# A change to a kernel

A Trainium2 kernel in raw Bass. Each change is traced through the code before it is run; then its result is given, and at the end why.

## The inputs

From the reference program:

~~~python
D_MODEL = 1024
BATCH = 1
SEQ = 1024
DEPTH = 2
DEC_BATCH = 8
DEC_SEQ = 1
PAST_LEN = 8192
PAGE_SIZE = 128
D_MIX = D_MODEL
S5_WIDTH = D_MIX // 4
S5_GROUP = 16
S5_GROUPS = S5_WIDTH // S5_GROUP
S5_STATE = 64
S5_DT_MIN = 1e-3
S5_DT_MAX = 1e-1
MLA_HEADS = 8
MLA_NOPE = 64
MLA_ROPE = 32
MLA_V = 64
MLA_WIDTH = MLA_HEADS * MLA_V
MLA_Q_LORA = D_MODEL // 4
MLA_KV_LORA = D_MODEL // 8
MLA_SCALE = (MLA_NOPE + MLA_ROPE) ** -0.5
ROPE_THETA = 10000.0
GLA_HEADS = 4
GLA_WIDTH = D_MIX - S5_WIDTH - MLA_WIDTH
GLA_DV = GLA_WIDTH // GLA_HEADS
GLA_DK = GLA_DV // 2
GLA_GATE_RANK = 16
GLA_GATE_NORM = 16.0
GLA_CHUNK = 64
D_FF = 11 * D_MODEL // 4
CONV_W = 3
QBLOCK = 128
RMS_EPS = 1e-6
NEG_INF = -1e30
IN_SPLITS = (S5_WIDTH, MLA_Q_LORA, MLA_KV_LORA, MLA_ROPE, GLA_HEADS * GLA_DK, GLA_HEADS * GLA_DK, GLA_WIDTH, GLA_GATE_RANK, GLA_WIDTH)
D_IN = sum(IN_SPLITS)
kernel_name = 'hymba_style_s5_mla_gla_convglu_step'
~~~

The reference program's inputs, by name, type and shape:

~~~text
x_prompt: float32 [1, 1024, 1024]
x_sample: float32 [8, 1, 1024]
cache_mla_ckv: float32 [2, 640, 128, 128]
cache_mla_krope: float32 [2, 640, 128, 32]
page_table: int32 [8, 64]
state_s5: float32 [2, 8, 16, 64, 2]
state_gla: float32 [2, 8, 4, 32, 64]
state_ffn_conv: float32 [2, 8, 2, 2816]
norm_mix_g: float32 [2, 1024]
w_in: float32 [2, 1024, 1456]
s5_a_re: float32 [2, 16, 64]
s5_a_im: float32 [2, 16, 64]
s5_log_dt: float32 [2, 16]
s5_b_re: float32 [2, 16, 64, 16]
s5_b_im: float32 [2, 16, 64, 16]
s5_c_re: float32 [2, 16, 16, 64]
s5_c_im: float32 [2, 16, 16, 64]
s5_d: float32 [2, 256]
s5_w_glu: float32 [2, 256, 256]
s5_b_glu: float32 [2, 256]
mla_q_norm_g: float32 [2, 256]
mla_w_qb: float32 [2, 256, 768]
mla_kv_norm_g: float32 [2, 128]
mla_w_uk: float32 [2, 128, 8, 64]
mla_w_uv: float32 [2, 128, 8, 64]
gla_w_gate: float32 [2, 16, 128]
gla_b_gate: float32 [2, 128]
gla_norm_g: float32 [2, 256]
w_out: float32 [2, 1024, 1024]
norm_ffn_g: float32 [2, 1024]
w_ffn_in: float32 [2, 1024, 5632]
ffn_conv_w: float32 [2, 3, 2816]
ffn_conv_b: float32 [2, 2816]
w_ffn_out: float32 [2, 2816, 1024]
norm_final_g: float32 [1024]
~~~

## The kernel

This version passes the check below. Parts that the changes do not touch are left out, as marked.

~~~python
import math
import concourse.bass as bass
from concourse import mybir
F32 = mybir.dt.float32
F32R = mybir.dt.float32r
I32 = mybir.dt.int32
U32 = mybir.dt.uint32
ALU = mybir.AluOpType
ACT = mybir.ActivationFunctionType
AX = mybir.AxisListType.X
P = 128
D_MODEL = 1024
SEQ = 1024
DEPTH = 2
SAMPLES = 8
PAST_LEN = 8192
PAGE = 128
TOKENS = SEQ + SAMPLES
# ... lines 19 to 24 left out
HEADS, NOPE, ROPE, V_DIM, LATENT, Q_LORA = 8, 64, 32, 64, 128, 256
MLA_SCALE = (NOPE + ROPE) ** -0.5
GLA_HEADS, GLA_DK, GLA_DV, GLA_RANK, GLA_CHUNK = 4, 32, 64, 16, 64
GLA_NORM = 16.0
D_FF = 2816
FT = D_FF // P
# ... lines 31 to 33 left out
KEYS_ROW = 8
QW = P + SAMPLES
KEYS_GROUP = 4
GATHERS = PAST_LEN // (P * KEYS_ROW)
GROUPS = PAST_LEN // (P * KEYS_GROUP)
# ... lines 39 to 49 left out
class Steps:
    def __init__(self, eng, sem, base=0):
        self.eng, self.sem, self.base, self.n = eng, sem, base, 0
    def link(self, ins):
        self.n += 1
        ins.then_inc(self.sem, 1)
        self.eng.wait_ge(self.sem, self.base + self.n)
# ... lines 57 to 59 left out
class Trunk:
    def __init__(self, nc, I, O, scratch):
        self.nc, self.I, self.O, self.scratch = nc, I, O, scratch
# ... lines 63 to 67 left out
        self.big = sb("big", [P, FT * TOKENS])
        self.wring = sb("wring", [P, 3 * D_FF])
        at = lambda name, shape, word, dt=F32R: nc.alloc_sbuf_tensor_at(name, shape, dt, offset=base + 4 * word)
# ... lines 71 to 83 left out
        self.kH = two("kH", [P, 512], (wring_at + 1344, wring_at + 2368))
        self.kL = two("kL", [P, 512], (wring_at + 1856, big_at + 21040))
        self.qpart = at("qpart", [P, SAMPLES * QW + 64], big_at + 21552)
        assert tail + 6 * D_MODEL <= KT * TOKENS + FT * TOKENS + 3 * D_FF
        self.cst = sb("cst", [P, CONST_COLS])
        self.rstd = sb("rstd", [P, TOKENS])
        self.s5par = sb("s5par", [P, 40, S5_GROUPS])
# ... lines 91 to 93 left out
        self.idx_f = sb("idx_f", [P, GATHERS, SAMPLES])
        self.idx_i = sb("idx_i", [P, GATHERS, SAMPLES], I32)
        self.idx_cur = sb("idx_cur", [P, 2, SAMPLES], I32)
        self.small = sb("small", [P, 64])
        self.ps = nc.alloc_psum_tensor("ps", [P, 8, 512], F32)
    def sb(self, name, shape, dt=F32):
        return self.nc.alloc_sbuf_tensor(name, shape, dt)
    def sem(self, name):
        s = self.nc.alloc_semaphore(name)
        self.sems.append(s)
        return s
# ... lines 105 to 108 left out
    def C(self, name, w=None):
        a, n = CONST_AT[name]
        return self.cst[:, a:a + (w or n)]
# ... lines 112 to 120 left out
        last = None
# ... lines 122 to 129 left out
        last = None
        for k, (wh, wl, xh, xl) in enumerate(terms):
# ... lines 132 to 143 left out
        nc, I, ps, xT, big, vec, cst, idx_f = self.nc, self.I, self.ps, self.xT, self.big, self.vec, self.cst, self.idx_f
        ident = self.C("ident", P)
# ... lines 146 to 199 left out
                dve.tensor_scalar(idx_f[:, :, :].rearrange("p g b -> p b g"), page, float(ROWS_PAGE), self.C("row"), ALU.mult, ALU.add).then_inc(z_dve, 1)
    def project(self):
        nc, ps, xT, hc, rstd, wring, s5par = self.nc, self.ps, self.xT, self.hc, self.rstd, self.wring, self.s5par
        L, T, V, C = self.of_layer, self.T, self.V, self.C
# ... lines 204 to 223 left out
        slot = lambda m: wring[:, (m % 4) * D_MODEL:(m % 4 + 1) * D_MODEL].rearrange("p (k c) -> p k c", k=KT)
        w_in = L("w_in").rearrange("(k p) n -> p k n", p=P)
        ones, ident = C("ones"), C("ident", P)
# ... lines 227 to 234 left out
        big = self.big
# ... lines 236 to 405 left out
    def s5(self):
        nc, ps, hc, big = self.nc, self.ps, self.hc, self.big
        L, T, V, C, W, par = self.of_layer, self.T, self.V, self.C, self.W, self.par
        ident, half_swap = C("ident", P), C("half_swap")
# ... lines 410 to 444 left out
        H = [W(2048 + i * 16 * HW, 16 * HW).rearrange("p (g k) -> p g k", g=16) for i in range(2)]
# ... lines 446 to 631 left out
    def gla(self):
        nc, ps, hc, big = self.nc, self.ps, self.hc, self.big
        L, T, V, C, W = self.of_layer, self.T, self.V, self.C, self.W
        ident, gmask, hblock = C("ident", P), C("gla_mask"), C("head_block")
# ... lines 636 to 663 left out
        at = [0]
        def take(n):
            at[0] += n
            return W(at[0] - n, n)
# ... lines 668 to 671 left out
        S = [take(256) for _ in range(RING)]
        um = take(256)
        osb = [take(256) for _ in range(2)]
        sq = take(256)
        st = take(8)
# ... lines 677 to 679 left out
        qs = take(64)
# ... lines 681 to 798 left out
                def spread(n):
                    if n >= 2:
                        act.wait_ge(c_o, n - 1)
                    t = n * P
                    for h in range(GLA_HEADS):
                        act.activation(qe4[n % 2][32 * h:32 * h + 32, h, :], qe[32 * h:32 * h + 32, t:t + P], ACT.Copy)
                    act.activation(qpad[n % 2][:, 0, 0:64], qe[:, t:t + 64], ACT.Copy)
                    act.activation(qpad[n % 2][:, 1, 64:128], qe[:, t + 64:t + 128], ACT.Copy).then_inc(c_pad, 1)
# ... lines 807 to 857 left out
                def back(n):
                    w = P if n < NB else SAMPLES
                    dve.wait_ge(c_o, n + 1)
                    if n >= 2:
                        dve.wait_ge(c_ot, n - 1)
                    o, o4 = osb[n % 2][0:w], osb[n % 2][0:w].rearrange("p (h v) -> p h v", h=4)
                    s.link(dve.tensor_copy(o, ps[0:w, 4 + n % 2, 0:256]))
                    s.link(TT(sq[0:w], o, o, ALU.mult))
                    s.link(dve.tensor_reduce(st[0:w, 0:4], sq[0:w].rearrange("p (h v) -> p h v", h=4), AX, ALU.add))
                    TS(st[0:w, 0:4], st[0:w, 0:4], 1.0 / GLA_DV, EPS, ALU.mult, ALU.add).then_inc(c_var, 1)
                    dve.wait_ge(c_sd, n + 1)
                    s.link(dve.reciprocal(st[0:w, 0:4], st[0:w, 0:4]))
                    TT(o4, o4, st[0:w, 0:4].unsqueeze(2).to_broadcast([w, 4, 64]), ALU.mult).then_inc(c_on, 1)
# ... lines 871 to 887 left out
    def mla_prompt(self):
        nc, ps, hc, rstd, big = self.nc, self.ps, self.hc, self.rstd, self.big
        L, T, V, C, W = self.of_layer, self.T, self.V, self.C, self.W
        ident, ones, swap, causal = C("ident", P), C("ones"), C("rope_swap"), C("causal")
# ... lines 892 to 919 left out
        at = [1344]
        def take(n):
            at[0] += n
            return W(at[0] - n, n)
        wqn, wqr, wuk = ([take(n) for _ in range(2)] for n in (256, 256, P))
        wqn, wqr = ([w.rearrange("p (k c) -> p k c", k=2) for w in ws] for ws in (wqn, wqr))
        wuv = take(HEADS * V_DIM)
# ... lines 927 to 929 left out
        st = W(256, 16)
        self.qs = qs = W(1024, 64).rearrange("p (b h) -> p b h", b=8)
        self.qr = qr = W(1088, 64).rearrange("p (b h) -> p b h", b=8)
        self.ckv_s, self.kpe_s, self.ct_s = W(1184, 8), self.wring[0:ROPE, 1192:1200], self.wring[0:8, 1200:1328]
# ... lines 934 to 937 left out
        keys = [[T(0), T(1)], [T(12), T(13)]]
        query = [[T(14), T(15)], [T(20), T(21)]]
        prob, pT = [T(16), T(17)], [T(18), T(19)]
# ... lines 941 to 972 left out
        with nc.Block() as block:
# ... lines 974 to 1008 left out
            def _(pe):
# ... lines 1010 to 1062 left out
                def scores(u):
                    p, z, q = units[u]
                    if u % NV == 0:
                        drained(pe, step_of[p, 6])
                        drained(pe, step_of[p, 9])
                        pe.wait_ge(d_kp, 4)
                    if u >= 2:
                        pe.wait_ge(e_p, u - 1)
                    n = (q + 1) * P
                    for c in range(0, n, 512):
                        w = min(512, n - c)
                        last = pe.matmul(ps[:, 2 * (u % 2) + c // 512, 0:w], query[p % 2][z][0:KQ, q * P:(q + 1) * P],
                                         keys[p % 2][z][0:KQ, c:c + w], start=True, stop=True)
                    last.then_inc(e_s, 1)
                def transposes(u):
                    p, z, q = units[u]
                    pe.wait_ge(e_p, u + 1)
                    for g in range(banks_of[u]):
                        at = first_bank[u] + g
                        if at >= 2:
                            pe.wait_ge(e_te, at - 1)
                        for kb in range(4 * g, min(4 * g + 4, q + 1)):
                            last = pe.transpose(ps[:, 4 + at % 2, (kb % 4) * P:(kb % 4 + 1) * P], prob[u % 2][:, kb * P:(kb + 1) * P], ident)
                        last.then_inc(e_t, 1)
                def values(u):
                    p, z, q = units[u]
                    pe.wait_ge(e_te, first_bank[u + 1])
                    if u >= 1:
                        pe.wait_ge(e_oe, u)
                    h = 2 * p + z
                    for kb in range(q + 1):
                        last = pe.matmul(ps[:, 6, 0:V_DIM], pT[u % 2][:, kb * P:(kb + 1) * P], vt[:, kb, h * V_DIM:(h + 1) * V_DIM],
                                         start=(kb == 0), stop=(kb == q))
                    last.then_inc(e_o, 1)
# ... lines 1097 to 1126 left out
            def _(act):
# ... lines 1128 to 1159 left out
                def exponentials(u):
                    p, z, q = units[u]
                    act.wait_ge(e_nb, u + 1)
                    if u >= 2:
                        act.wait_ge(e_t, first_bank[u - 1])
                    n = (q + 1) * P
                    act.activation(prob[u % 2][:, 0:n], ps[:, 2 * (u % 2):2 * (u % 2) + 2, :].rearrange("p b n -> p (b n)")[:, 0:n],
                                   ACT.Exp, bias=st[:, u % 2:u % 2 + 1], scale=MLA_SCALE,
                                   accum_out=st[:, 2 + u % 2:3 + u % 2]).then_inc(e_p, 1)
                def output(u):
                    p, z, q = units[u]
                    act.wait_ge(e_r, u + 1)
                    act.wait_ge(e_o, u + 1)
                    act.activation(otok[p % 2][:, q, z * V_DIM:(z + 1) * V_DIM], ps[:, 6, 0:V_DIM], ACT.Copy,
                                   scale=st[:, 4 + u % 2:5 + u % 2]).then_inc(e_oe, 1)
# ... lines 1175 to 1196 left out
            def _(dve):
                TT, TS, STT = dve.tensor_tensor, dve.tensor_scalar, dve.scalar_tensor_tensor
# ... lines 1199 to 1213 left out
                for m in range(2):
                    STT(T(9 + m), T(9 + m), V(V_QN + m), rstd[:, :], ALU.mult, ALU.mult).then_inc(d_n, 1)
                def drain(p, j):
# ... lines 1217 to 1222 left out
                    elif j < 10:
# ... lines 1224 to 1226 left out
                        if j < 6:
                            dve.sem_inc(e_xd, 1)
                        else:
                            for z in range(2):
                                rows = slice(ROPE * z, ROPE * z + ROPE)
                                last = TT(query[w][z][NOPE:KQ, :], cosq[rows], sinq[rows], ALU.add)
                            last.then_inc(e_xd, 1)
                            dve.wait_ge(e_xd, kinds[:k + 1].count("D"))
                            for z in range(2):
                                h = 2 * p + z
                                for i in range(4):
                                    dve.tensor_copy(qr[32 * i:32 * i + 32, :, h:h + 1], query[w][z][NOPE:KQ, SEQ:TOKENS].unsqueeze(2))
                    else:
                        for z in range(2):
                            h = 2 * p + z
                            last = dve.tensor_copy(qs[:, :, h:h + 1], ps[:, bank, z * SAMPLES:(z + 1) * SAMPLES].unsqueeze(2))
                        last.then_inc(e_xd, 1)
                def maxima(u):
                    p, z, q = units[u]
                    n = (q + 1) * P
                    dve.wait_ge(e_s, u + 1)
                    two = ps[:, 2 * (u % 2):2 * (u % 2) + 2, :].rearrange("p b n -> p (b n)")
                    s.link(TT(two[:, n - P:n], two[:, n - P:n], causal, ALU.add))
                    s.link(dve.reduce_max(st[:, 6 + u % 2:7 + u % 2], two[:, 0:n], AX))
                    if u >= 2:
                        dve.wait_ge(e_p, u - 1)
                    TS(st[:, u % 2:u % 2 + 1], st[:, 6 + u % 2:7 + u % 2], -MLA_SCALE, None, ALU.mult).then_inc(e_nb, 1)
                def reciprocals(u):
# ... lines 1255 to 1257 left out
                    dve.reciprocal(st[:, 4 + u % 2:5 + u % 2], st[:, 2 + u % 2:3 + u % 2]).then_inc(e_r, 1)
                def copies(u):
                    p, z, q = units[u]
                    for g in range(banks_of[u]):
                        at = first_bank[u] + g
                        w = (min(4 * g + 4, q + 1) - 4 * g) * P
                        dve.wait_ge(e_t, at + 1)
                        if u >= 2:
                            dve.wait_ge(e_o, u - 1)
                        dve.tensor_copy(pT[u % 2][:, 4 * g * P:4 * g * P + w], ps[:, 4 + at % 2, 0:w]).then_inc(e_te, 1)
                for j in (0, 4, 5, 6, 10):
                    drain(0, j)
                maxima(0)
                maxima(1)
                for t in range(1, QT, 2):
                    dve.wait_ge(e_vm, t + 1)
                    dve.tensor_copy(vt[:, t, :], ps[:, 5, :]).then_inc(e_vd, 1)
                dve.wait_ge(d_out, 64)
                for u in range(NU):
                    p, v = u // NV, u % NV
                    copies(u)
                    reciprocals(u)
                    if u + 2 < NU:
                        maxima(u + 2)
                    if 2 <= v < 2 + NS and p + 1 < PAIRS and STEPS[v - 2] == "D":
                        drain(p + 1, v - 2)
# ... lines 1284 to 1290 stand in the diff
        f_sd = self.sem("f_sd")
        f_q = self.sem("f_q")
# ... lines 1293 to 1354 stand in the diff
                sp.dma_start(wuv, L("mla_w_uv").rearrange("l h n -> l (h n)")).then_inc(f_wuv, 16)
            @block.gpsimd
# ... lines 1357 to 1580 stand in the diff
                    dve.tensor_copy(hc[rows, 2:6, SEQ:TOKENS], v[rows, :, z, :])
    def project_out(self):
        nc, xT, hc, sH, sL = self.nc, self.xT, self.hc, self.streamH, self.streamL
        o_w = self.sem("o_w")
        o_wh = self.sem("o_wh")
        o_wl = self.sem("o_wl")
        o_h = self.sem("o_h")
        o_l = self.sem("o_l")
        o_mm = self.sem("o_mm")
        o_ev = self.sem("o_ev")
        w_out = self.of_layer("w_out").rearrange("(k p) n -> p k n", p=P)
        raw = self.stream_raw[:, :, :].rearrange("p k n -> p (k n)")
        raw = [raw[:, m * D_MODEL:(m + 1) * D_MODEL] for m in range(KT)]
        wH, wL = self.downH, self.downL
        with nc.Block() as block:
            @block.sync
            def _(sp):
                for m in range(KT):
                    sp.dma_start(raw[m].rearrange("p (k c) -> p k c", k=KT), w_out[:, :, m * P:(m + 1) * P]).then_inc(o_w, 16)
# ... lines 1600 to 1612 left out
            def _(act):
                def weights(m):
# ... lines 1615 to 1617 left out
                    act.activation(wH[m % 2][:, :], raw[m], ACT.Copy).then_inc(o_wh, 1)
# ... lines 1619 to 1625 left out
            def _(dve):
                def weights(m):
                    dve.wait_ge(o_wh, m + 1)
                    dve.tensor_tensor(wL[m % 2][:, :], raw[m], wH[m % 2][:, :], ALU.subtract).then_inc(o_wl, 1)
                for k in range(KT):
                    dve.wait_ge(o_h, k + 1)
                    dve.tensor_tensor(sL[:, k, :], hc[:, k, :], sH[:, k, :], ALU.subtract).then_inc(o_l, 1)
                    if k < 2:
                        weights(k)
                for m in range(KT):
# ... lines 1636 to 1638 left out
                    dve.tensor_tensor(n3(xT[:, m, :]), n3(xT[:, m, :]), self.psn(3 * (m % 2)), ALU.add).then_inc(o_ev, 1)
    def ffn(self):
        nc, ps, xT, hc, rstd = self.nc, self.ps, self.xT, self.hc, self.rstd
        L, V, C, vec = self.of_layer, self.V, self.C, self.vec
        ident, ones = C("ident", P), C("ones")
# ... lines 1644 to 1673 left out
        raw = [work[:, i * D_MODEL:(i + 1) * D_MODEL].rearrange("p (k c) -> p k c", k=KT) for i in range(2)]
# ... lines 1675 to 1686 left out
        LINKS = 4
# ... lines 1688 to 1704 left out
        with nc.Block() as block:
# ... lines 1706 to 1827 left out
            def _(dve):
                TT, TS, STT = dve.tensor_tensor, dve.tensor_scalar, dve.scalar_tensor_tensor
# ... lines 1830 to 1850 left out
                def up(i, parity):
                    for t in range(2):
                        f = 2 * i + t
                        last = last_pair(i) and t == 1
                        st = Steps(dve, g_dve, f * LINKS + 1)
# ... lines 1856 to 1891 left out
    def final(self):
        nc, ps, xT, hc, big, rstd = self.nc, self.ps, self.xT, self.hc, self.big, self.rstd
        C, V = self.C, self.V
        ident, ones = C("ident", P), C("ones")
# ... lines 1896 to 1985 left out
    half = ROPE // 2
# ... lines 1987 to 1992 left out
def kernel(**inputs):
# ... lines 1994 to 1999 left out
    I = {n: nc.dram_tensor(f"in_{n}", a.shape, mybir.dt.from_np(a.dtype), kind="ExternalInput").ap() for n, a in arrays.items()}
# ... lines 2001 to 2008 left out
~~~

## The check

Each version is built for the chip and then run in the instruction-level simulator with its race detector on. The run must end, and the outputs must be finite and agree with the reference within bounds. A version can fail by a data race, a semaphore race, a deadlock, NaN or inf, wrong values, a read of memory that it has not written, or a refusal by the build. The simulator fills memory that was never written with NaN and refuses most reads of bytes that still belong to an earlier tile.

## Change 1, to the kernel above

~~~diff
--- before.py
+++ after.py
@@ -1284,7 +1284,7 @@
     def mla_sample(self):
         nc, ps, hc, big = self.nc, self.ps, self.hc, self.big
         L, T, V, C, W = self.of_layer, self.T, self.V, self.C, self.W
-        ident = C("ident", P)
+        ident, ones = C("ident", P), C("ones")
         f_zero = self.sem("f_zero")
         f_wuv = self.sem("f_wuv")
         f_self = self.sem("f_self")
@@ -1293,62 +1293,72 @@
         f_k = [[self.sem(f"f_k{s}_{b}") for b in range(SAMPLES)] for s in range(2)]
         f_idx = self.sem("f_idx")
         f_kt = self.sem("f_kt")
-        f_kh = self.sem("f_kh")
-        f_kte = self.sem("f_kte")
-        f_ls = self.sem("f_ls")
-        f_sa = self.sem("f_sa")
-        f_rl = self.sem("f_rl")
+        f_ke = [self.sem(f"f_ke{i}") for i in range(2)]
         f_rt = self.sem("f_rt")
         f_rte = self.sem("f_rte")
+        f_rs = self.sem("f_rs")
         f_s = self.sem("f_s")
         f_sc = self.sem("f_sc")
+        f_mt = self.sem("f_mt")
+        f_mx = self.sem("f_mx")
+        f_sb = self.sem("f_sb")
+        f_dg = self.sem("f_dg")
         f_nm = self.sem("f_nm")
         f_p = self.sem("f_p")
-        f_pt = self.sem("f_pt")
-        f_pte = self.sem("f_pte")
-        f_pv = self.sem("f_pv")
+        f_v = self.sem("f_v")
+        f_oe = self.sem("f_oe")
+        f_ob = self.sem("f_ob")
         f_oc = self.sem("f_oc")
+        f_me = self.sem("f_me")
+        f_md = self.sem("f_md")
         f_end = self.sem("f_end")
         f_dve = self.sem("f_dve")
-        at = {"big": 0, "wring": 2880}
-        def take(n, where="big"):
+        at = {"big": 0, "wring": 1344}
+        def take(n, where="wring"):
             a = at[where]
             at[where] = a + n
-            assert at[where] <= {"big": 21040, "wring": 3 * D_FF}[where]
+            assert at[where] <= {"big": FT * TOKENS, "wring": 3 * D_FF}[where]
             return (big if where == "big" else self.wring)[:, a:a + n]
-        BW = SAMPLES * SAMPLES + SAMPLES
-        KB = [[take(KEYS_ROW * LATENT) for _ in range(SAMPLES)] for _ in range(2)]
-        RB = [take(SAMPLES * KEYS_ROW * ROPE, w).rearrange("p (b x) -> p b x", b=SAMPLES) for w in ("big", "wring")]
-        kH, kL, qpart = self.kH, self.kL, self.qpart[:, :]
-        low = take(512)[0:64]
-        score = [self.rstd[0:64, i * 512:(i + 1) * 512] for i in range(2)]
-        rord = take(512).rearrange("p (j b c) -> p j b c", j=KEYS_GROUP, c=ROPE)
-        rtb = take(2 * 512)
-        pTp = take(KEYS_GROUP * SAMPLES * BW, "wring").rearrange("p (j x) -> p j x", j=KEYS_GROUP)
-        qrp = take(2 * P).rearrange("p (h x) -> p h x", h=2)
-        prob = [take(512, "wring")[0:64] for _ in range(2)]
+        KB = [[take(KEYS_ROW * LATENT, "big") for _ in range(SAMPLES)] for _ in range(2)]
+        RB = [take(SAMPLES * KEYS_ROW * ROPE, "big").rearrange("p (b x) -> p b x", b=SAMPLES) for _ in range(2)]
+        KBUFS, KBANKS = 4, 3
+        KT_ = [take(512, "big") for _ in range(KBUFS)]
+        rtb = [take(2 * 512) for _ in range(2)]
+        qrb = take(SAMPLES * 32)
+        raw = [take(256) for _ in range(2)]
+        pT = [take(256) for _ in range(2)]
+        diag = [take(P) for _ in range(2)]
+        osb = [take(P) for _ in range(2)]
+        acc = [take(P + 1) for _ in range(2)]
+        selT = take(256)[0:64]
+        sel = take(P).rearrange("p (s r) -> p s r", s=2)
+        selw = take(P).rearrange("p (s r) -> p s r", s=2)
+        selfw = take(64)[0:64]
+        mine = take(P + 1)[0:64]
         out = take(P)[0:64]
-        wuv = self.s5par[:, :, :].rearrange("p a b -> p (a b)")[:, 0:HEADS * V_DIM]
         oT = take(64)
         px = take(8)[0:64]
         pxT = take(64)[0:8]
-        st = take(16)[0:64]
-        m = [st[:, 0:1], st[:, 1:2]]
-        nm = [st[:, 2:3], st[:, 3:4]]
-        alpha = [st[:, 4:5], st[:, 5:6]]
-        rs = [st[:, 6:7], st[:, 7:8]]
-        lsum, mx = st[:, 8:9], st[:, 9:10]
-        own = lambda t, b: t[:, b * 64:b * 64 + 64]
-        qhigh = qpart[:, 0:SAMPLES * QW].rearrange("p (b x) -> p b x", b=SAMPLES)[:, :, 0:SAMPLES]
-        qlow = qpart[:, 64:64 + SAMPLES * QW].rearrange("p (b x) -> p b x", b=SAMPLES)[:, :, 0:SAMPLES]
-        KBANKS = 3
-        last_use = (7, 8, 6)
-        GR = GROUPS
-        TURNS = GR // 4 - 1
-        def place(i, n):
-            return 4 * i + n, n % 2, n // 2 % 2, n % 2, i + n // 4
+        row = take(64)[0:1]
+        rowx = take(256)[0:1]
+        st = take(32)
+        wuv = self.s5par[:, :, :].rearrange("p a b -> p (a b)")[:, 0:HEADS * V_DIM]
+        m = [[st[:, 2 * z + i:2 * z + i + 1] for i in range(2)] for z in range(2)]
+        nb = [st[:, 4 + i:5 + i] for i in range(2)]
+        alpha = [st[:, 6 + i:7 + i] for i in range(2)]
+        mx = st[:, 8:9]
+        wl, nbl = [st[:, 10 + z:11 + z] for z in range(2)], [st[:, 12 + z:13 + z] for z in range(2)]
+        mine_max, mine_nb, mine_w, total = (st[0:64, 14 + i:15 + i] for i in range(4))
+        q_of = lambda b: self.qs[:, b, :]
+        GR = 2 * GATHERS
         ckv_rows = self.I["cache_mla_ckv"].rearrange("l n (q s) c -> (l n q) (s c)", s=KEYS_ROW)
         krope_rows = self.I["cache_mla_krope"].rearrange("l n (q s) c -> (l n q) (s c)", s=KEYS_ROW)
+        def place(g):
+            n, z = g // 2, g % 2
+            return n % 2, n // 2, [4 * z + i for i in range(4)]
+        def lanes(c, i, j=None):
+            a = c * P + i * 32
+            return slice(a, a + 32) if j is None else slice(a + 8 * j, a + 8 * j + 8)
         with nc.Block() as block:
             @block.sync
             def _(sp):
@@ -1357,224 +1367,290 @@
             def _(pool):
                 pool.tensor_copy(self.idx_i[:, :, :], self.idx_f[:, :, :]).then_inc(f_idx, 1)
                 pool.wait_ge(f_idx, 1)
-                pool.tensor_scalar(self.idx_f[:, :, :], self.idx_f[:, :, :], float(ckv_rows.shape[0] // DEPTH), None, ALU.add)
-                def gather(n, slot, first):
-                    if not first:
-                        pool.wait_ge(f_sc, 2 * n - 2)
-                    pool.tensor_copy(self.idx_cur[:, slot, :].unsqueeze(1), self.idx_i[:, bass.ds(n, 1), :]).then_inc(f_idx, 1)
-                    pool.wait_ge(f_idx, n + 2)
+                for n in range(GATHERS):
+                    slot = n % 2
                     for b in range(SAMPLES):
-                        if not first:
-                            used = pool.to_reg(16 * (n - 1) + (b + 1))
-                            pool.wait_ge(f_idx, 1)
-                            pool.wait_ge(f_pv, used)
-                        at = bass.IndirectOffsetOnAxis(self.idx_cur[:, slot, b:b + 1].bitcast(U32), 0)
+                        if n >= 2:
+                            g = 2 * (n - 2) + b // 4
+                            pool.wait_ge(f_v, 4 * g + b % 4 + 1)
+                        at = bass.IndirectOffsetOnAxis(self.idx_i[:, n, b:b + 1].bitcast(U32), 0)
                         pool.indirect_dma_start(KB[slot][b], None, ckv_rows, at).then_inc(f_k[slot][b], 16)
                         pool.indirect_dma_start(RB[slot][:, b, :], None, krope_rows, at).then_inc(f_k[slot][b], 16)
-                gather(0, 0, True)
-                gather(1, 1, True)
-                with pool.Fori(0, GATHERS // 2 - 1) as i:
-                    gather(2 * i + 2, 0, False)
-                    gather(2 * i + 3, 1, False)
+                pool.tensor_scalar(self.idx_f[:, :, :], self.idx_f[:, :, :], float(ckv_rows.shape[0] // DEPTH), None, ALU.add)
             @block.tensor
             def _(pe):
+                def rotary(g, r):
+                    slot, turn, samples = place(g)
+                    for b in samples[2 * r:2 * r + 2]:
+                        pe.wait_ge(f_k[slot][b], 32 * turn + 32)
+                    if g or r:
+                        pe.wait_ge(f_rte, 2 * g + r)
+                    for x in range(4):
+                        b, c = samples[2 * r + x // 2], x % 2
+                        last = pe.transpose(ps[:, 3, x * P:(x + 1) * P], RB[slot][:, b, c * P:(c + 1) * P], ident)
+                    last.then_inc(f_rt, 1)
+                def latent(g, q):
+                    slot, turn, samples = place(g)
+                    b, c, at = samples[q // 2], q % 2, 8 * g + q
+                    pe.wait_ge(f_k[slot][b], 32 * turn + 32)
+                    if at >= KBANKS:
+                        pe.wait_ge(f_ke[(at - KBANKS) % 2], (at - KBANKS) // 2 + 1)
+                    for j in range(4):
+                        last = pe.transpose(ps[:, at % KBANKS, j * P:(j + 1) * P], KB[slot][b][:, (4 * c + j) * P:(4 * c + j + 1) * P], ident)
+                    last.then_inc(f_kt, 1)
+                def rotary_scores(g):
+                    samples = place(g)[2]
+                    pe.wait_ge(f_rte, 2 * g + 2)
+                    if g >= 2:
+                        pe.wait_ge(f_sc, g - 1)
+                    for i in range(4):
+                        for c in range(2):
+                            keys = rtb[g % 2][:, (2 * i + c) * P:(2 * i + c + 1) * P]
+                            last = pe.matmul(ps[:, 4 + g % 2, lanes(c, i)], keys, qrb[:, samples[i] * 32:samples[i] * 32 + 32],
+                                             start=(i == 0 and c == 0), stop=False)
+                    last.then_inc(f_rs, 1)
+                def scores(g, q):
+                    i, c, at = q // 2, q % 2, 8 * g + q
+                    b = place(g)[2][i]
+                    pe.wait_ge(f_ke[at % 2], at // 2 + 1)
+                    for j in range(4):
+                        last = pe.matmul(ps[:, 4 + g % 2, lanes(c, i, j)], KT_[at % KBUFS][:, j * P:(j + 1) * P], q_of(b),
+                                         start=False, stop=(q == 7 and j == 3))
+                    last.then_inc(f_s, 1)
+                def turned(g):
+                    pe.wait_ge(f_sc, g + 1)
+                    if g >= 2:
+                        pe.wait_ge(f_oc, g - 1)
+                    for c in range(2):
+                        last = pe.transpose(ps[:, 6, c * P:(c + 1) * P], raw[g % 2][:, c * P:(c + 1) * P], ident)
+                    last.then_inc(f_mt, 1)
+                def lowered(g):
+                    pe.wait_ge(f_dg, g + 1)
+                    pe.matmul(ps[:, 6, 0:P], ones, diag[g % 2], start=True, stop=True).then_inc(f_nm, 1)
+                def values(g, i):
+                    slot, _, samples = place(g)
+                    if i == 0:
+                        pe.wait_ge(f_p, g + 1)
+                        if g >= 1:
+                            pe.wait_ge(f_oe, g)
+                    for j in range(4):
+                        for c in range(2):
+                            keys = KB[slot][samples[i]][:, (4 * c + j) * P:(4 * c + j + 1) * P]
+                            last = pe.matmul(ps[:, 7, lanes(0, i, j)], keys, pT[g % 2][:, lanes(c, i, j)],
+                                             start=(i == 0 and j == 0 and c == 0), stop=(i == 3 and j == 3 and c == 1))
+                    last.then_inc(f_v, 1)
+                def back(g):
+                    pe.wait_ge(f_oe, g + 1)
+                    pe.wait_ge(f_sb, min(g + 2, GR))
+                    if g >= 1:
+                        pe.wait_ge(f_oc, g)
+                    for c in range(2):
+                        pe.matmul(ps[:, 6, 384:385], pT[g % 2][:, c * P:(c + 1) * P], ones[:, 0:1], start=(c == 0), stop=(c == 1))
+                    pe.transpose(ps[:, 6, 256:384], osb[g % 2], ident).then_inc(f_ob, 1)
                 x = ps[0:64, 4, 0:SAMPLES]
                 pe.matmul(x, W(1024, 64), self.ckv_s, start=True, stop=False)
                 pe.matmul(x, W(1088, 64)[0:ROPE], self.kpe_s, start=False, stop=True).then_inc(f_self, 1)
+                pe.wait_ge(f_sd, 1)
+                pe.transpose(ps[0:8, 6, 0:64], px, ident[0:64, 0:64])
+                for z in range(2):
+                    pe.matmul(ps[:, 5, z:z + 1], selT[:, z * P:(z + 1) * P], mine_max, start=True, stop=True)
+                    last = pe.transpose(ps[:, 7, z * 64:z * 64 + 64], selT[:, z * P:(z + 1) * P], ident[0:64, 0:64])
+                last.then_inc(f_self, 1)
+                pe.wait_ge(f_sd, 2)
+                pe.matmul(ps[0:64, 6, 128:256], pxT, self.ct_s, start=True, stop=True).then_inc(f_self, 1)
                 pe.wait_ge(f_sd, 3)
-                pe.transpose(ps[0:8, 6, 0:64], px, ident[0:64, 0:64]).then_inc(f_self, 1)
-                pe.wait_ge(f_sd, 4)
-                pe.matmul(ps[0:64, 7, 0:P], pxT, self.ct_s, start=True, stop=True).then_inc(f_self, 1)
-                pe.wait_ge(f_sd, 5)
-                pe.wait_ge(f_q, 2)
-                def turn_over(i, n):
-                    g, slot = place(i, n)[:2]
-                    made, free = pe.to_reg(g + 3), pe.to_reg(g + 1)
-                    pe.wait_ge(f_q, 2)
-                    pe.wait_ge(f_p, made)
-                    pe.wait_ge(f_pte, free)
-                    for j in range(KEYS_GROUP):
-                        last = pe.transpose(ps[:, 6, j * 64:(j + 1) * 64], prob[slot][:, j * P:(j + 1) * P], ident[0:64, 0:64])
-                    last.then_inc(f_pt, 1)
-                def scores(i, n):
-                    g, slot, k, half, r = place(i, n)
-                    def transposes(b):
-                        pe.wait_ge(f_k[k][b], 32 * r + 32)
-                        pe.wait_ge(f_kte, 8 * g + (last_use[b] if b < KBANKS else 8 + b + 1 - KBANKS))
-                        for j in range(KEYS_GROUP):
-                            key = KEYS_GROUP * half + j
-                            last = pe.transpose(ps[:, b % KBANKS, j * P:(j + 1) * P], KB[k][b][:, key * P:(key + 1) * P], ident)
-                        last.then_inc(f_kt, 1)
-                        if b % 4 == 3:
-                            h = b // 4
-                            pe.wait_ge(f_rte, 2 * g + (h + 1))
-                            pe.wait_ge(f_rl, 2 * g + (h + 1))
-                            for j in range(KEYS_GROUP):
-                                last = pe.transpose(ps[:, 3, j * P:(j + 1) * P], rord[:, j, :, :].rearrange("p b c -> p (b c)"), ident)
-                            last.then_inc(f_rt, 1)
-                    for b in range(KBANKS):
-                        transposes(b)
-                    pe.wait_ge(f_sa, g + 1)
-                    for b in range(SAMPLES):
-                        pe.wait_ge(f_kte, 8 * g + (b + 9))
-                        pe.matmul(ps[:, 4 + slot, :], qpart[:, b * P:(b + 1) * P], kH[b % 2][:, :], start=(b == 0), stop=False)
-                        pe.matmul(ps[:, 4 + slot, :], qpart[:, b * P:(b + 1) * P], kL[b % 2][:, :], start=False, stop=False).then_inc(f_s, 1)
-                        if b + KBANKS < SAMPLES:
-                            transposes(b + KBANKS)
-                    if not (isinstance(i, int) and i == 0 and n == 0):
-                        turn_over(i, n - 1)
-                    for h in range(2):
-                        pe.wait_ge(f_rte, 2 * g + (h + 2))
-                        last = pe.matmul(ps[:, 4 + slot, :], qrp[:, h, :], rtb[:, h * 512:(h + 1) * 512], start=False, stop=(h == 1))
-                    last.then_inc(f_sc, 1)
-                def values(i, n):
-                    g, slot, k, half, _ = place(i, n)
-                    pe.wait_ge(f_pte, g + 2)
-                    pe.wait_ge(f_oc, g + 1)
-                    for b in range(SAMPLES):
-                        for j in range(KEYS_GROUP):
-                            key = KEYS_GROUP * half + j
-                            last = pe.matmul(ps[0:64, 7, 0:P], own(pTp[:, j, :], b), KB[k][b][:, key * P:(key + 1) * P],
-                                             start=(b == 0 and j == 0), stop=(b == SAMPLES - 1 and j == KEYS_GROUP - 1))
-                        last.then_inc(f_pv, 1)
-                scores(0, 0)
-                with pe.Fori(0, TURNS) as i:
-                    for n in range(1, 5):
-                        scores(i, n)
-                        values(i, n - 1)
-                for n in range(1, 4):
-                    scores(TURNS, n)
-                    values(TURNS, n - 1)
-                turn_over(TURNS, 3)
-                values(TURNS, 3)
+                pe.wait_ge(f_q, 1)
+                for q in range(KBANKS):
+                    latent(0, q)
+                rotary(0, 0)
+                rotary(0, 1)
+                for g in range(GR + 1):
+                    more, late = g < GR, g >= 1
+                    if more:
+                        rotary_scores(g)
+                    for q in range(8):
+                        if more:
+                            scores(g, q)
+                            nxt = 8 * g + q + KBANKS
+                            if nxt < 8 * GR:
+                                latent(nxt // 8, nxt % 8)
+                        if late:
+                            if q == 0:
+                                turned(g - 1)
+                            if q == 2:
+                                lowered(g - 1)
+                            if q == 4 and g >= 2:
+                                back(g - 2)
+                            if q in (4, 5, 6):
+                                values(g - 1, q - 4)
+                            if q == 6:
+                                values(g - 1, 3)
+                        if g + 1 < GR and q in (4, 6):
+                            rotary(g + 1, q // 2 - 2)
+                back(GR - 1)
+                pe.wait_ge(f_oc, GR)
+                for z in range(2):
+                    last = pe.matmul(ps[0:1, 0, z * P:(z + 1) * P], m[z][1], ident, start=True, stop=True)
+                last.then_inc(f_me, 1)
+                pe.wait_ge(f_md, 2)
+                pe.matmul(ps[0:64, 1, 2:3], row, ones[0:1, 0:1], start=True, stop=True)
+                for z in range(2):
+                    last = pe.matmul(ps[:, 1, z:z + 1], rowx[:, z * P:(z + 1) * P], ones[0:1, 0:1], start=True, stop=True)
+                last.then_inc(f_me, 1)
+                pe.wait_ge(f_md, 4)
+                for z in range(2):
+                    pe.matmul(ps[0:64, 2, 0:P + 1], selw[:, z, :], acc[z], start=(z == 0), stop=False)
+                pe.matmul(ps[0:64, 2, 0:P + 1], selfw, mine, start=False, stop=True).then_inc(f_me, 1)
                 pe.wait_ge(f_end, 1)
-                pe.transpose(ps[:, 6, 0:64], out, ident[0:64, 0:64]).then_inc(f_self, 1)
+                pe.transpose(ps[:, 6, 0:64], out, ident[0:64, 0:64]).then_inc(f_me, 1)
                 pe.wait_ge(f_end, 2)
                 pe.wait_ge(f_wuv, 16)
                 for h in range(HEADS):
                     last = pe.matmul(ps[:, 5, h * 8:h * 8 + 8], wuv[:, (h // 2) * P:(h // 2 + 1) * P], oT[:, h:64:8], start=True, stop=True)
-                last.then_inc(f_self, 1)
+                last.then_inc(f_me, 1)
             @block.scalar
             def _(act):
-                act.wait_ge(f_sd, 2)
-                act.activation(px, px, ACT.Exp, bias=nm[1], scale=MLA_SCALE, accum_out=lsum).then_inc(f_sd, 1)
-                def keys(g):
-                    for b in range(SAMPLES):
-                        act.wait_ge(f_kt, 8 * g + (b + 1))
-                        act.wait_ge(f_s, 8 * g + (b + 1))
-                        act.activation(kH[b % 2][:, :], ps[:, b % KBANKS, :], ACT.Copy).then_inc(f_kh, 1)
-                def low_scores(g, slot):
-                    act.wait_ge(f_sc, g + 2)
-                    act.wait_ge(f_sa, g + 2)
-                    act.activation(low, ps[64:128, 4 + slot, :], ACT.Copy).then_inc(f_ls, 1)
-                def exponentials(g, slot):
-                    act.wait_ge(f_nm, g + 1)
-                    act.wait_ge(f_pt, g + 1)
-                    act.activation(alpha[slot], m[1 - slot], ACT.Exp, bias=nm[slot])
-                    act.activation(prob[slot], score[slot], ACT.Exp, bias=nm[slot], scale=MLA_SCALE,
-                                   accum_out=rs[slot]).then_inc(f_p, 1)
-                with act.Fori(0, GR // 2) as i:
-                    for slot in range(2):
-                        keys(2 * i + slot)
-                        low_scores(2 * i + slot, slot)
-                        exponentials(2 * i + slot, slot)
-                act.wait_ge(f_self, 4)
+                def key(at):
+                    act.wait_ge(f_kt, at + 1)
+                    if at >= KBUFS:
+                        act.wait_ge(f_s, at + 1 - KBUFS)
+                    act.activation(KT_[at % KBUFS], ps[:, at % KBANKS, :], ACT.Copy).then_inc(f_ke[0], 1)
+                def scores(g):
+                    act.wait_ge(f_s, 8 * g + 8)
+                    act.activation(raw[g % 2], ps[:, 4 + g % 2, 0:256], ACT.Copy).then_inc(f_sc, 1)
+                def exponentials(g):
+                    act.wait_ge(f_dg, g + 1)
+                    if g >= 2:
+                        act.wait_ge(f_oc, g - 1)
+                    act.activation(alpha[g % 2], m[g % 2][1 - g // 2 % 2], ACT.Exp, bias=nb[g % 2], scale=MLA_SCALE)
+                    act.wait_ge(f_sb, g + 1)
+                    if g >= 2:
+                        act.wait_ge(f_ob, g - 1)
+                    act.activation(pT[g % 2], raw[g % 2], ACT.Exp, scale=MLA_SCALE).then_inc(f_p, 1)
+                def output(g):
+                    act.wait_ge(f_v, 4 * g + 4)
+                    if g >= 2:
+                        act.wait_ge(f_ob, g - 1)
+                    act.activation(osb[g % 2], ps[:, 7, 0:P], ACT.Copy).then_inc(f_oe, 1)
+                key(0)
+                key(2)
+                for g in range(GR + 1):
+                    if g >= 1:
+                        scores(g - 1)
+                    if g < GR:
+                        key(8 * g + 4)
+                    if g >= 1:
+                        exponentials(g - 1)
+                    if g < GR:
+                        key(8 * g + 6)
+                    if g + 1 < GR:
+                        key(8 * g + 8)
+                    if g >= 1:
+                        output(g - 1)
+                    if g + 1 < GR:
+                        key(8 * g + 10)
+                act.wait_ge(f_md, 3)
+                act.activation(mine_w, mine_max, ACT.Exp, bias=mine_nb, scale=MLA_SCALE)
+                for z in range(2):
+                    last = act.activation(wl[z], m[z][1], ACT.Exp, bias=nbl[z], scale=MLA_SCALE)
+                last.then_inc(f_end, 1)
+                act.wait_ge(f_me, 4)
                 act.activation(oT, ps[:, 6, 0:64], ACT.Copy).then_inc(f_end, 1)
             @block.vector
             def _(dve):
                 TT, TS, STT = dve.tensor_tensor, dve.tensor_scalar, dve.scalar_tensor_tensor
-                for sem, n in ((f_kte, 8), (f_rte, 1), (f_s, 2), (f_sc, 1), (f_sa, 2), (f_p, 2), (f_pt, 2), (f_pte, 1), (f_pv, 8), (f_oc, 1)):
-                    dve.sem_inc(sem, n)
                 s = Steps(dve, f_dve)
-                for t in (pTp, qpart.bitcast(F32), qrp):
+                for t in (qrb, acc[0], acc[1]):
                     last = dve.memset(t, 0.0)
+                dve.memset(mine[:, P:P + 1], 1.0)
                 last.then_inc(f_zero, 1)
+                for z in range(2):
+                    src = ident[0:64, 32 * z:32 * z + 32].rearrange("p (i h) -> p i h", h=8).unsqueeze(2).to_broadcast([64, 4, 4, 8])
+                    dve.tensor_copy(selT[:, z * P:(z + 1) * P].rearrange("p (i j h) -> p i j h", i=4, j=4), src)
                 dve.wait_ge(f_self, 1)
                 s.link(TT(px, ps[0:64, 4, 0:SAMPLES], C("self_mask")[0:64], ALU.add))
-                s.link(dve.reduce_max(mx, px, AX))
-                TS(m[1], mx, MLA_SCALE, None, ALU.mult).then_inc(f_sd, 1)
-                TS(nm[1], mx, -MLA_SCALE, None, ALU.mult).then_inc(f_sd, 1)
+                s.link(dve.reduce_max(mine_max, px, AX))
+                TS(px, px, mine_max, None, ALU.is_ge).then_inc(f_sd, 1)
                 dve.wait_ge(f_self, 2)
                 dve.tensor_copy(pxT, ps[0:8, 6, 0:64]).then_inc(f_sd, 1)
+                for z in range(2):
+                    dve.tensor_copy(m[z][1], ps[:, 5, z:z + 1])
+                    dve.tensor_copy(sel[:, z, :], ps[:, 7, z * 64:z * 64 + 64])
                 dve.wait_ge(f_self, 3)
-                dve.tensor_copy(out, ps[0:64, 7, 0:P]).then_inc(f_sd, 1)
+                dve.tensor_copy(mine[:, 0:P], ps[0:64, 6, 128:256]).then_inc(f_sd, 1)
                 dve.wait_ge(f_zero, 1)
-                s.link(dve.tensor_copy(qhigh, self.qs))
-                TT(qlow, self.qs, qhigh, ALU.subtract).then_inc(f_q, 1)
-                for b in range(SAMPLES):
-                    rows = slice(ROPE * (b % 4), ROPE * (b % 4 + 1))
-                    last = dve.tensor_copy(qrp[rows, b // 4, 8 * b:8 * b + 8], self.qr[rows, b, :])
+                for j in range(4):
+                    rows = slice(ROPE * j, ROPE * j + ROPE)
+                    last = dve.tensor_copy(qrb[rows].rearrange("p (b j h) -> p j b h", j=4, h=8)[:, j], self.qr[rows, :, :])
                 last.then_inc(f_q, 1)
-                dve.wait_ge(f_sd, 5)
-                def reorder(i, n, h):
-                    g, _, k, half, r = place(i, n)
-                    for b in range(4 * h, 4 * h + 4):
-                        dve.wait_ge(f_k[k][b], 32 * r + 32)
-                    if not (isinstance(g, int) and g == 0 and h == 0):
-                        dve.wait_ge(f_rt, 2 * g + h)
-                    keys = RB[k][:, 4 * h:4 * h + 4, :].rearrange("p b (z j c) -> p z j b c", z=2, j=KEYS_GROUP)
-                    dve.tensor_copy(rord, keys[:, half]).then_inc(f_rl, 1)
-                def rotary(g, h):
-                    dve.wait_ge(f_rt, 2 * g + (h + 1))
-                    dve.wait_ge(f_sc, g + 1)
-                    dve.tensor_copy(rtb[:, h * 512:(h + 1) * 512], ps[:, 3, :]).then_inc(f_rte, 1)
-                def low_key(g, b):
-                    dve.wait_ge(f_kh, 8 * g + (b + 1))
-                    TT(kL[b % 2][:, :], ps[:, b % KBANKS, :], kH[b % 2][:, :], ALU.subtract).then_inc(f_kte, 1)
-                def keys(i, n):
-                    g = place(i, n)[0]
-                    for b in range(SAMPLES):
-                        if b % 4 == 0:
-                            reorder(i, n, b // 4)
-                        low_key(g, b)
-                        if b % 4 == 3:
-                            rotary(g, b // 4)
-                def maxima(g, slot, s):
-                    dve.wait_ge(f_ls, g + 1)
+                def rotary(g, r):
+                    dve.wait_ge(f_rt, 2 * g + r + 1)
+                    if g >= 2:
+                        dve.wait_ge(f_rs, g - 1)
+                    dve.tensor_copy(rtb[g % 2][:, r * 512:(r + 1) * 512], ps[:, 3, :]).then_inc(f_rte, 1)
+                def key(at):
+                    dve.wait_ge(f_kt, at + 1)
+                    if at >= KBUFS:
+                        dve.wait_ge(f_s, at + 1 - KBUFS)
+                    dve.tensor_copy(KT_[at % KBUFS], ps[:, at % KBANKS, :]).then_inc(f_ke[1], 1)
+                def maxima(g):
+                    new, old = m[g % 2][g // 2 % 2], m[g % 2][1 - g // 2 % 2]
+                    dve.wait_ge(f_mt, g + 1)
+                    if g >= 2:
+                        dve.wait_ge(f_p, g - 1)
+                        dve.wait_ge(f_nm, g - 1)
+                    dve.reduce_max(mx, ps[:, 6, 0:256], AX).then_inc(f_mx, 1)
+                    dve.wait_ge(f_mx, g + 1)
+                    s.link(TS(new, mx, old, None, ALU.max))
+                    TS(nb[g % 2], new, -MLA_SCALE, None, ALU.mult)
+                    TS(diag[g % 2], ident, new, -1.0, ALU.mult, ALU.mult).then_inc(f_dg, 1)
+                def lower(g):
+                    dve.wait_ge(f_nm, g + 1)
+                    both = raw[g % 2].rearrange("p (c x) -> p c x", c=2)
+                    TT(both, both, ps[:, 6, 0:P].unsqueeze(1).to_broadcast([P, 2, P]), ALU.add).then_inc(f_sb, 1)
+                def update(g):
                     dve.wait_ge(f_p, g + 1)
-                    TT(score[slot], ps[0:64, 4 + slot, :], low, ALU.add).then_inc(f_sa, 1)
-                    dve.wait_ge(f_sa, g + 3)
-                    s.link(dve.reduce_max(mx, score[slot], AX))
-                    s.link(TS(m[slot], mx, MLA_SCALE, m[1 - slot], ALU.mult, ALU.max))
-                    TS(nm[slot], m[slot], -1.0, None, ALU.mult).then_inc(f_nm, 1)
-                def spread(g):
-                    dve.wait_ge(f_pt, g + 3)
-                    dve.wait_ge(f_pv, 8 * g + 8)
-                    dst = pTp.rearrange("p j (b x) -> p j b x", b=SAMPLES)[:, :, :, 0:SAMPLES]
-                    dve.tensor_copy(dst, ps[:, 6, 0:256].rearrange("p (j b h) -> p j b h", j=KEYS_GROUP, b=SAMPLES)).then_inc(f_pte, 1)
-                def sums(g, slot, s):
-                    dve.wait_ge(f_p, g + 3)
-                    s.link(STT(lsum, lsum, alpha[slot], rs[slot], ALU.mult, ALU.add))
-                def update(g, slot):
-                    dve.wait_ge(f_pv, 8 * g + 16)
-                    STT(out, out, alpha[slot], ps[0:64, 7, 0:P], ALU.mult, ALU.add).then_inc(f_oc, 1)
-                    dve.wait_ge(f_oc, g + 2)
-                def group(i, n, s):
-                    g, slot = place(i, n)[:2]
-                    keys(i, n)
-                    spread(g - 1)
-                    maxima(g, slot, s)
-                    sums(g, slot, s)
-                    update(g - 1, 1 - slot)
-                FIRST = s.n
-                s = Steps(dve, f_dve, FIRST)
-                keys(0, 0)
-                maxima(0, 0, s)
-                sums(0, 0, s)
-                FIRST += s.n
-                with dve.Fori(0, TURNS) as i:
-                    s = Steps(dve, f_dve, i * 12 + FIRST)
-                    for n in range(1, 5):
-                        group(i, n, s)
-                assert s.n == 12
-                s = Steps(dve, f_dve, FIRST + 12 * TURNS)
-                for n in range(1, 4):
-                    group(TURNS, n, s)
-                spread(GR - 1)
-                update(GR - 1, 1)
-                s.link(dve.reciprocal(lsum, lsum))
-                TS(out, out, lsum, None, ALU.mult).then_inc(f_end, 1)
-                dve.wait_ge(f_self, 5)
+                    dve.wait_ge(f_ob, g + 1)
+                    STT(acc[g % 2], acc[g % 2], alpha[g % 2], ps[:, 6, 256:385], ALU.mult, ALU.add).then_inc(f_oc, 1)
+                key(1)
+                rotary(0, 0)
+                rotary(0, 1)
+                for g in range(GR + 1):
+                    if g < GR:
+                        key(8 * g + 3)
+                    if g >= 1:
+                        maxima(g - 1)
+                    if g < GR:
+                        key(8 * g + 5)
+                    if g >= 1:
+                        lower(g - 1)
+                    if g < GR:
+                        key(8 * g + 7)
+                    if g + 1 < GR:
+                        rotary(g + 1, 0)
+                    if g >= 2:
+                        update(g - 2)
+                    if g + 1 < GR:
+                        key(8 * g + 9)
+                        rotary(g + 1, 1)
+                update(GR - 1)
+                dve.wait_ge(f_me, 1)
+                top = ps[0:1, 0, 0:256].rearrange("p (x j h) -> p x h j", j=4, h=8)
+                dve.reduce_max(row.rearrange("p (x h) -> p x h", h=8), top, AX).then_inc(f_md, 1)
+                dve.wait_ge(f_md, 1)
+                dve.tensor_copy(rowx.rearrange("p (x j h) -> p x j h", j=4, h=8),
+                                row.rearrange("p (x h) -> p x h", h=8).unsqueeze(2).to_broadcast([1, 8, 4, 8])).then_inc(f_md, 1)
+                dve.wait_ge(f_me, 2)
+                TS(mine_nb, ps[0:64, 1, 2:3], -MLA_SCALE, None, ALU.mult)
+                TS(st[:, 12:14], ps[:, 1, 0:2], -MLA_SCALE, None, ALU.mult).then_inc(f_md, 1)
+                dve.wait_ge(f_end, 1)
+                for z in range(2):
+                    TS(selw[:, z, :], sel[:, z, :], wl[z], None, ALU.mult)
+                TS(selfw, ident[0:64, 0:64], mine_w, None, ALU.mult).then_inc(f_md, 1)
+                dve.wait_ge(f_me, 3)
+                s.link(dve.reciprocal(total, ps[0:64, 2, P:P + 1]))
+                TS(out, ps[0:64, 2, 0:P], total, None, ALU.mult).then_inc(f_end, 1)
+                dve.wait_ge(f_me, 5)
                 v = ps[:, 5, 0:64].rearrange("p (t z b) -> p t z b", z=2, b=8)
                 for z in range(2):
                     rows = slice(64 * z, 64 * z + 64)
~~~

### Trace

1. The hunks in order:
- Head of `mla_sample`: adds `ones`. It removes f_kh, f_kte, f_ls, f_sa, f_rl, f_pt, f_pte, f_pv and adds f_ke[0..1], f_rs, f_mt, f_mx, f_sb, f_dg, f_v, f_oe, f_ob, f_me, f_md.
- Buffers: KB, RB and four KT_ in `big`. rtb, qrb, raw, pT, diag, osb, acc, selT, sel, selw, selfw, mine, out, oT, row, rowx and st lie in `wring` from 1344.
- Pool: unrolled gathers that wait on f_v.
- PE: banks 0-2 hold latent transposes, 3 rotary, 4/5 scores, 6 turned/lowered/back, 7 values. A combining tail counts on f_me, f_md and f_end.
- ACT: even keys, raw copies, exponentials, output, tail weights, oT.
- DVE: selectors, odd keys, rotary, maxima, lower, update, tail.

2. Space and views. `big` takes 16*1024 + 2*2048 + 4*512 = 22528 words, and FT*TOKENS = 22*1032 = 22704. `wring`: rtb ends at 3392, qrb 3648, raw 4160, pT 4672, diag 4928, osb 5184, acc 5442, selT 5698, sel 5826, selw 5954, selfw 6018, mine 6147, out 6275. The rest stays far below 8448. The self-key inputs sit below 1344, so they are not overlapped.

3. Setup. DVE makes selT, then px and mine_max, and raises f_sd to 1 on `is_ge`. PE waits for 1, then reads px, mine_max and selT, and raises f_self to 2. DVE waits 2 and raises f_sd to 2 after the pxT copy, then copies banks 5 and 7. PE at f_sd 2 writes bank 6 only, and DVE has finished reading bank 6 by then. The mine copy raises f_sd to 3, and PE waits 3 before the loop. m[z][1], the `old` of g=0 and g=1 (1 - 0 = 1), is written there.

4. Key ring. ACT handles at = 0, 2, 4... on f_ke[0], DVE the odd ones on f_ke[1]. Does the count name the right copy? latent at=3 waits f_ke[0] >= 1, which is key(0). at=14 waits f_ke[1] >= 11//2+1 = 6, and keys 1,3,5,7,9,11 are six. scores(at) waits at//2+1 on its parity, which is correct. The KT_ slot at%4 is rewritten after `f_s >= at+1-KBUFS`, so its last reader has finished.

5. Progress. In g=1, DVE runs key 11, maxima(0), key 13, lower(0), key 15. ACT runs scores(0), key 12, exponentials(0), key 14. PE q=0 issues latent 11 and turned(0); q=2 issues latent 13, then lowered(0), needing f_dg 1, which maxima(0) gives. q=4 values need f_p 1, from exponentials(0) after f_sb 1, and lower(0) needs f_nm 1, from lowered(0), and stands behind key 13. q=6 needs key 14, after exponentials. In g=2, back(0) at q=4 needs f_oe 1 and f_sb 2, and lower(1) needs key 21, whose latent went out at q=2. No cycle. For g=16 only the late half runs, and back(14) waits f_sb min(16,16). It closes.

6. Bank 6 between PE and DVE. turned(g) follows `f_oc >= g-1`, so update(g-2) has read 256:385. For turned(1), values(0) already waited f_p 1, which implies f_sb 1, so lower(0) is done. lowered follows f_dg, after reduce_max. back(g) waits `f_sb` for g+2, so lower(g+1) is over. update waits f_ob g+1. No collision.

7. Banks 3, 4, 5, 7. Bank 3 waits f_rte 2g+r. rotary_scores(g) waits f_sc g-1, covering ACT's raw(g-2) read. values(g) waits f_oe g. osb and pT are rewritten only after f_ob g-1, that is back(g-2). Starts: one start per bank clears the bits, later lanes overwrite and then add, as the Trainium skill on PSUM gives for groups in disjoint columns.

8. Gathers. n=2, b=0 waits f_v 1, i.e. values(0, 0), the last reader of KB[0][0]; RB[0] was transposed earlier on PE. n=7, b=7 waits 4*11+4 = 48 = values(11,3). Each slot's semaphore reaches 32 per turn, and no further pair is issued before the reader has waited. It closes. The last m: g = 14, 15 give g//2%2 = 1, so m[z][1] in the tail is the final one.

9. Tail, f_md and f_me. f_md: row 1, rowx 2, nbl 3, selfw 4. f_me: m rows 1, columns 2, combined sum 3, out transposed 4, last product 5. The waits match these counts.

10. Tail, f_end. Increments: ACT `last.then_inc(f_end, 1)` after wl gives 1. DVE `TS(out, ps[0:64, 2, 0:P], total, ...).then_inc(f_end, 1)` gives 2. ACT oT gives 3. Does PE's `pe.wait_ge(f_end, 1)` before `pe.transpose(ps[:, 6, 0:64], out, ...)` order it after the write of `out`? DVE waits f_end 1 before selw and raises f_md to 4 after it. PE waited f_md 4 before the combining matmuls, so f_end is already 1 when PE arrives. The wait is met by wl and says nothing about `out`. DVE meanwhile waits f_me 3, does the reciprocal, waits for its link, and only then writes `out`. No other semaphore stands between that write and the PE read. The transpose reads `out` unordered with, and in practice before, its write.

11. Consequence for the next wait. `pe.wait_ge(f_end, 2)` is meant for oT. DVE's out increment and ACT's oT increment (after f_me 4) are themselves unordered, so either can meet it: a semaphore race and a second data race on oT. Both come after the `out` conflict in program order.

12. Does the read of `out` meet never-written bytes instead? Words 6147 to 6275 of wring may have been used by earlier phases whose lines are left out; this cannot be settled. The conflicting pair exists whatever the bytes hold.

13. Weighing. The main loop closes. The certain fault is PE's read of `out` against DVE's write, caused by f_end being advanced by ACT before it. Ranked after it: the ambiguous f_end 2 wait, then a possible unwritten read. The forecast is a data race.

Verdict before the run: it fails with a data race (chance of passing: 4 in 100).

### Result

The version failed with a data race.

~~~text
RaceCondition: Single-core race (core 0)
WRITE(wring) without proper synchronization with prior op READ(wring) which is PE instruction #3390, but this WRITE is only synchronized with PE instructions through #3389.
Prior Instruction I-8595 :  PE Matmult wait:S[f_end]>=1 out=[dt.float32@ps_set+3072:[[4096, 128], [1, 64]]] in=[dt.float32@cst_set:[[2187, 64], [1, 64]], dt.float32@wring_set+6147:[[8448, 64], [1, 128]]] start_tensor_calc=True stop_tensor_calc=True is_transpose=True tile_size=(64, 128) tile_position=(0, 0)  update:S[f_me]++1
Current Instruction I-9517 : DVE TensorScalarPtr wait:S[f_dve]>=19 out=[dt.float32@wring_set+6147:[[8448, 64], [1, 128]]] in=[dt.float32@ps_set+1024:[[4096, 64], [1, 128]], dt.float32@wring_set+6748:[[8448, 64], [1, 1]]] op0=AluOpType.mult reverse0=False op1=AluOpType.bypass reverse1=False apply_transpose=False is_tensor_scalar_addr=False is_scalar_tensor_tensor=False is_tensor_tensor_scan=False negate_second_output=False  update:S[f_end]++1
  F
~~~

## Trying a fix

Step 10 found this fault. PE #3390 (I-8595) is the transpose that reads `out` at wring_set+6147 on f_end>=1; I-9517 is DVE's later write, which increments f_end second. Step 11's `pe.wait_ge(f_end, 2)` is off by the same one. Both waits must rise by one.

~~~diff
--- before.py
+++ after.py
@@ -1502,7 +1502,7 @@
                     pe.matmul(ps[0:64, 2, 0:P + 1], selw[:, z, :], acc[z], start=(z == 0), stop=False)
                 pe.matmul(ps[0:64, 2, 0:P + 1], selfw, mine, start=False, stop=True).then_inc(f_me, 1)
-                pe.wait_ge(f_end, 1)
+                pe.wait_ge(f_end, 2)
                 pe.transpose(ps[:, 6, 0:64], out, ident[0:64, 0:64]).then_inc(f_me, 1)
-                pe.wait_ge(f_end, 2)
+                pe.wait_ge(f_end, 3)
                 pe.wait_ge(f_wuv, 16)
                 for h in range(HEADS):
~~~

f_end now counts a chain: ACT's weights 1, DVE's `out` 2, ACT's `oT` 3. The third increment needs f_me 4 from the transpose, so it cannot meet PE's wait for 2. DVE needs only f_end 1 and f_me 3 before writing `out`, so no cycle forms. No space changes. The remaining risk is a value error in the new combination or a conflict in the following phase or second layer, which the early stop may have hidden; a pass is likely. Chance of passing: 87 in 100.

The patched version passed the check.

The pass confirms that waits of 2 and 3 remove the reported race and leave no deadlock, wrong value or second fault that the check sees; the patched version was not run on a chip. The patch cures the fault and gives up no part of the change, since both orders are real dependencies. A separate semaphore for the write of `out`, with PE waiting on that, would also do. The two raised waits were not tested apart.

## Why change 1 failed

A wait orders a read after a write only if its count cannot be reached before the producer's own increment or one that is ordered after the write. The rule comes from the code and the message. Before the change, DVE's write of `out` made the first increment of `f_end` and ACT's `oT` the second, so PE's waits for 1 and 2 each named their producer.

A chip would be harmed. The Trainium skill's big-picture page says engines synchronize only through semaphores, and PE could transpose stale bytes. No chip run shows this.

The trace in hindsight. Step 10 decided it, by listing the `f_end` increments and showing that `f_md` 4 already implies `f_end` 1. Step 2's sum puts the start of `out` where the message has it. Step 11's second fault was not reached by the failing run; in the patched version the order of the increments is fixed. Step 12's doubt about earlier contents rested on left-out lines and stays open for the failing version. The patched version differs from it only in the two waits, so its pass also bears out the space, the main loop and the gathers as steps 2 to 8 closed them.

To carry over. When a rewritten tail puts an earlier increment on a semaphore already used as a hand-off, number all its increments in order and check that each wait that has to order a read cannot be met before the increment of the producer of the data read next, or one ordered after that write.
